# A change to a kernel

A Trainium2 kernel in raw Bass. Each change is traced through the code before it is run; then its result is given, and at the end why.

## The inputs

From the reference program:

~~~python
D_MODEL = 1024
BATCH = 1
SEQ = 512
DEPTH = 1
CHUNK = 64
HEAD_DIM = 64
D_MIX = D_MODEL
LRU_WIDTH = D_MIX // 2
LRU_BLOCKS = LRU_WIDTH // HEAD_DIM
LRU_BLOCK_DIM = LRU_WIDTH // LRU_BLOCKS
CONV_WIDTH = 4
LRU_C = 8.0
SWA_HEADS = D_MIX // 4 // HEAD_DIM
SWA_KV_HEADS = max(SWA_HEADS // 2, 1)
SWA_GROUP = SWA_HEADS // SWA_KV_HEADS
SWA_WIDTH = SWA_HEADS * HEAD_DIM
WINDOW = 128
SWA_NW = WINDOW // CHUNK
SB_HEADS = D_MIX // 4 // HEAD_DIM
SB_WIDTH = SB_HEADS * HEAD_DIM
SB_BLOCK = 128
SPLIT_SIZES = (LRU_WIDTH, LRU_WIDTH, SWA_WIDTH, SWA_KV_HEADS * HEAD_DIM, SWA_KV_HEADS * HEAD_DIM, SB_WIDTH, SB_WIDTH, SB_WIDTH)
PROJ_WIDTH = sum(SPLIT_SIZES)
NUM_BUCKETS = 32
MAX_DISTANCE = 128
N_EXPERTS = 32
TOP_K = 4
D_EXPERT = D_MODEL
SWIGLU_ALPHA = 1.702
SWIGLU_LIMIT = 7.0
MOE_BLOCK = 256
DN_ALPHA = (2 * DEPTH) ** 0.25
DN_BETA = (8 * DEPTH) ** -0.25
LN_EPS = 1e-5
RMS_EPS = 1e-6
kernel_name = 'hybrid_lru_swa_stickbreak_moe_deepnorm'
def setup_inputs(seed: int = 0) -> dict:
    key = jax.random.key(seed)
    k = jax.random.split(key, 32)
    L, D = DEPTH, D_MODEL
    def nrm(i, shape, scale):
        return scale * jax.random.normal(k[i], shape, jnp.float32)
    u = jax.random.uniform(k[31], (L, LRU_WIDTH), jnp.float32, 0.9, 0.999)
    a0 = u ** (1.0 / LRU_C)
    lru_lambda = jnp.log(a0) - jnp.log1p(-a0)
    return {
        'x': nrm(0, (BATCH, SEQ, D), 1.0),
        'ln_in_g': 1.0 + nrm(1, (D,), 0.02),
        'ln_in_b': nrm(2, (D,), 0.02),
        'rel_bias': nrm(3, (NUM_BUCKETS, SWA_HEADS), 0.5),
        'w_in': nrm(4, (L, D, PROJ_WIDTH), D ** -0.5),
        'b_in': nrm(5, (L, PROJ_WIDTH), 0.01),
        'conv_w': nrm(6, (L, CONV_WIDTH, LRU_WIDTH), CONV_WIDTH ** -0.5),
        'conv_b': nrm(7, (L, LRU_WIDTH), 0.01),
        'w_rg_a': nrm(8, (L, LRU_BLOCKS, LRU_BLOCK_DIM, LRU_BLOCK_DIM), LRU_BLOCK_DIM ** -0.5),
        'b_rg_a': nrm(9, (L, LRU_WIDTH), 0.01),
        'w_rg_x': nrm(10, (L, LRU_BLOCKS, LRU_BLOCK_DIM, LRU_BLOCK_DIM), LRU_BLOCK_DIM ** -0.5),
        'b_rg_x': nrm(11, (L, LRU_WIDTH), 0.01),
        'lru_lambda': lru_lambda,
        'sinks': nrm(12, (L, SWA_HEADS), 0.5),
        'grp_gain': 1.0 + nrm(13, (L, D_MIX), 0.02),
        'w_out': nrm(14, (L, D_MIX, D), DN_BETA * D_MIX ** -0.5),
        'b_out': nrm(15, (L, D), 0.01),
        'ln1_g': 1.0 + nrm(16, (L, D), 0.02),
        'ln1_b': nrm(17, (L, D), 0.02),
        'w_router': nrm(18, (L, D, N_EXPERTS), D ** -0.5),
        'b_router': nrm(19, (L, N_EXPERTS), 0.01),
        'w_exp_in': nrm(20, (L, N_EXPERTS, D, 2 * D_EXPERT), D ** -0.5),
        'b_exp_in': nrm(21, (L, N_EXPERTS, 2 * D_EXPERT), 0.01),
        'w_exp_out': nrm(22, (L, N_EXPERTS, D_EXPERT, D), DN_BETA * D_EXPERT ** -0.5),
        'b_exp_out': nrm(23, (L, N_EXPERTS, D), 0.01),
        'ln2_g': 1.0 + nrm(24, (L, D), 0.02),
        'ln2_b': nrm(25, (L, D), 0.02),
    }
def setup_inputs(seed=0):
    import zlib
    import numpy as np
    out = dict(_drawn_inputs(seed))
    spreads = {}
    factors = {'b_rg_a': 24.066,
     'b_rg_x': 8.0,
     'sinks': 7.746,
     'grp_gain': 3.163,
     'b_out': 3.976,
     'b_router': 3.049,
     'b_exp_in': 8.0,
     'b_exp_out': 8.0,
     'ln2_g': 8.094,
     'ln2_b': 7.99}
    for name, (base, spread) in spreads.items():
        noise = np.random.default_rng([zlib.crc32(name.encode()), seed]).standard_normal(out[name].shape)
        drawn = base * np.exp(spread * noise) if base else spread * noise
        out[name] = jnp.asarray(drawn.astype(out[name].dtype))
    for name, factor in factors.items():
        out[name] = (out[name] * factor).astype(out[name].dtype)
    return out
~~~

## The kernel

This version passes the check below. Parts that the changes do not touch are left out, as marked.

~~~python
import math
from contextlib import ExitStack
import concourse.bass as bass
import numpy as np
from concourse import mybir
F32 = mybir.dt.float32
F32R = mybir.dt.float32r
BF16 = mybir.dt.bfloat16
I32 = mybir.dt.int32
ALU = mybir.AluOpType
ACT = mybir.ActivationFunctionType
AX = mybir.AxisListType
P = 128
SEQ = 512
D = 1024
NT = SEQ // P
KD = D // P
LRU_TILES = 4
CHUNK = 64
NCH = SEQ // CHUNK
BKT = 32
NREL = 192
E = 32
TOPK = 4
F = 1024
SLOTS = 128
ALPHA_DN = 2.0 ** 0.25
LN_EPS = 1e-5
RMS_EPS = 1e-6
# ... lines 30 to 33 left out
def most_over():
    best = 0
    for k in range(1, MORE_PER_EXPERT + 1):
        n = min(E, SEQ * TOPK // (SLOTS * k + 1))
        left = min(SEQ * TOPK - n * (SLOTS * k + 1), SEQ) if n < E else 0
        best = max(best, n * k + max(left - 1, 0) // SLOTS)
# ... lines 40 to 42 left out
PARTS = 4
CW = 2048
# ... lines 45 to 55 left out
C_STRICT = C_TRI + P
C_ONES = C_STRICT + P
C_IOTA = C_ONES + P
C_REL = C_IOTA + P
C_ESEL = C_REL + NREL
# ... lines 61 to 68 stand in the diff
V_BA = V_CONVB + 4
V_BX = V_BA + 4
# ... lines 71 to 74 left out
V_LNB = V_LNG + KD
NVEC = V_LNB + KD
KEYS = [512, 384, 256, 128]
KOFF = [0, 512, 896, 1152]
KALL = 1280
# ... lines 80 to 92 left out
def constant_table():
# ... lines 94 to 100 left out
    c[:BKT, C_REL:C_REL + NREL] = t5_buckets()[None, :] == np.arange(BKT)[:, None]
    c[:3 * E, C_ESEL:C_ESEL + E] = (np.arange(3 * E) % E)[:, None] == np.arange(E)[None, :]
# ... lines 103 to 119 stand in the diff
def hybrid_layer(nc, t, out):
    ctx = ExitStack()
    with ctx:
        def sem(name):
            return ctx.enter_context(nc.semaphore(name))
# ... lines 125 to 131 left out
        psum = ctx.enter_context(nc.psum_tensor("banks", [P, 8, 512], F32))
        cst = sb("cst", [P, NCONST])
# ... lines 134 to 141 left out
        strict = cst[:, C_STRICT:C_STRICT + P]
        ones = cst[:, C_ONES:C_ONES + P]
        mix = ExitStack()
        def mb(name, shape, dt=F32):
            return sb(name, shape, dt, mix)
# ... lines 147 to 156 left out
        qbd = mb("qbd", [P, 2, NCH, P])
        kdup = mb("kdup", [P, 2, CHUNK + SEQ])
        vdup = mb("vdup", [P, NT, 2, P])
        vshift = mb("vshift", [P, NT, 2, P])
        zl = mb("zl", [P, 2, KALL])
# ... lines 162 to 169 left out
        tmp = mb("tmp", [P, SEQ])
# ... lines 171 to 184 left out
        esink = mb("esink", [P, 16])
        w_rt = mb("w_rt", [P, KD, E])
# ... lines 187 to 192 stand in the diff
        best = mb("best", [P, NT])
# ... lines 194 to 200 stand in the diff
        scaled = [sbq[:, 2 * i:2 * i + 2, :].rearrange("p a s -> p (a s)") for i in range(2)]
# ... lines 202 to 208 stand in the diff
        rel_in, row_in, wide_in = sem("rel_in"), sem("row_in"), sem("wide_in")
        rel_ready, rel_copied, rel_out = sem("rel_ready"), sem("rel_copied"), sem("rel_out")
# ... lines 211 to 219 left out
        job_ready, job_copied = sem("job_ready"), sem("job_copied")
# ... lines 221 to 223 left out
        w_exp, w_ready = sem("w_exp"), sem("w_ready")
        av_ready, av_copied = sem("av_ready"), sem("av_copied")
        kdup_ready, vshift_ready = sem("kdup_ready"), sem("vshift_ready")
# ... lines 227 to 234 stand in the diff
        bsrc_in, bparts_ready, bsrc_free = sem("bsrc_in"), sem("bparts_ready"), sem("bsrc_free")
        h1_out = sem("h1_out")
        acc_scaled, acc_out = sem("acc_scaled"), sem("acc_out")
        h1T_ready, h1T_copied = sem("h1T_ready"), sem("h1T_copied")
        rt_in, rt_ready = sem("rt_in"), sem("rt_ready")
        top_ready, top_exp, hot_ready, rank_sums = sem("top_ready"), sem("top_exp"), sem("hot_ready"), sem("rank_sums")
# ... lines 241 to 256 left out
        with mix, nc.Block() as block:
            @block.sync
            def _(sp):
                for i in range(NT):
                    sp.dma_start(x[:, i, :], t["x"][P * i:P * i + P, :]).then_inc(x_in[i], 16)
                for g in range(MIX_CHUNKS):
                    if g == 1:
                        sp.wait_ge(param_in, 16)
                    if g >= MIX_RAW:
                        sp.wait_ge(job_ready, DONE_WITH[g - MIX_RAW])
                    sp.dma_start(mixer_raw(g), mixer_chunk(g)).then_inc(mix_in[g % MIX_RAW], 16)
                for q in list(range(MIX_RAW, RAW)) + list(range(MIX_RAW)):
                    if q == MIX_RAW:
                        sp.wait_ge(lru_out, LRU_TILES)
                    elif q == 0:
                        sp.wait_ge(out_ready, NT)
                    sp.dma_start(raw[:, q, :], t["w_exp_in"][0, P * q:P * q + P, :]).then_inc(raw_in[q], 16)
                for i in range(NT):
                    sp.wait_ge(h1_ready, i + 1)
                    sp.dma_start(h1_dram[P * i:P * i + P, :], x[:, i, :]).then_inc(h1_out, 16)
                for i in range(NT):
                    sp.wait_ge(acc_scaled, i + 1)
                    sp.dma_start(acc_dram[P * i:P * i + P, :], scaled[i]).then_inc(acc_out, 16)
                sp.dma_start(acc_dram[SEQ:SEQ + P, :], scaled_pad).then_inc(acc_out, 16)
            @block.scalar
            def _(act):
                act.dma_start(vec[:, :], t["channel_params"]).then_inc(param_in, 16)
                act.dma_start(cst[:, :], t["constants"]).then_inc(cst_in, 16)
# ... lines 285 to 294 left out
                act.activation(rstd[:, :], rstd[:, :], ACT.Sqrt).then_inc(std_ready, 1)
                act.wait_ge(small_ready, 1)
                act.activation(sp_b[:, :], sp_a[:, :], ACT.Exp, scale=-1.0).then_inc(sp_exp, 1)
                act.wait_ge(param_in, 16)
                for k in range(KD):
                    act.wait_ge(hT_ready, k + 1)
                    act.activation(hT[:, k, :], psum[:, k, :], ACT.Identity, scale=vec[:, V_LNG + k:V_LNG + k + 1],
                                   bias=vec[:, V_LNB + k:V_LNB + k + 1]).then_inc(hT_copied, 1)
# ... lines 303 to 308 left out
                def job(name):
                    n = JOB[name]
                    bank = psum[:, n % 4, :]
                    act.wait_ge(job_ready, n + 1)
                    kind, c = name[:-1], int(name[-1]) if name[-1].isdigit() else 0
                    if kind == "bq":
                        for b in range(2):
                            r = slice(64 * b, 64 * b + 64)
                            last = act.activation(sbq[r, 2 * c + b, :], bank[r, :], ACT.Identity, scale=0.125,
                                                  bias=q8[r, 2 + c:3 + c])
                    elif kind == "bk":
                        last = act.activation(sbk[:, c, :], bank, ACT.Identity,
                                              bias=vec[:, V_BIN + 14 + c:V_BIN + 15 + c])
# ... lines 322 to 326 left out
                    elif kind == "sq":
                        for b in range(2):
                            r = slice(64 * b, 64 * b + 64)
                            last = act.activation(qbd[r, c, :, 64 * b:64 * b + 64],
                                                  bank[r, :].rearrange("p (c q) -> p c q", c=NCH), ACT.Identity,
                                                  scale=0.125, bias=q8[r, c:c + 1])
                    elif name == "sk":
                        for j in range(2):
                            r = slice(64 * j, 64 * j + 64)
                            last = act.activation(kdup[r, j, CHUNK:CHUNK + SEQ], bank[r, :], ACT.Identity,
                                                  bias=vec[r, V_BIN + 10:V_BIN + 11])
# ... lines 338 to 341 left out
                    elif kind == "x":
                        last = act.activation(conv_in[:, c, 3:3 + SEQ], bank, ACT.Identity,
                                              bias=vec[:, V_BIN + c:V_BIN + c + 1])
                    elif kind == "g":
                        last = act.activation(y[:, c, :], bank, ACT.Gelu_apprx_tanh,
                                              bias=vec[:, V_BIN + 4 + c:V_BIN + 5 + c])
                    elif kind == "w":
# ... lines 349 to 354 stand in the diff
                            r = slice(64 * b, 64 * b + 64)
                            src = bank[r, :].rearrange("p (c b q) -> p c b q", b=2, q=CHUNK)
# ... lines 357 to 359 left out
                    else:
# ... lines 361 to 369 stand in the diff
                            act.wait_ge(res_ready, 1)
                        job(n)
                    elif what == "z":
                        act.wait_ge(z_ready, n + 1)
                        if n:
                            act.wait_ge(sums_used, n)
                            act.wait_ge(w_ready, n)
# ... lines 377 to 383 left out
                        act.activation(lg, lg, ACT.Ln, bias=1.0).then_inc(z_logs, 1)
                    elif what == "s":
                        act.wait_ge(sums_used, n + 1)
                        act.activation(z, z, ACT.Exp).then_inc(w_exp, 1)
                    elif what == "a" and n % 2:
                        act.wait_ge(av_ready, n // 2 + 1)
                        act.activation(y[:, 6 + n // 2, :], psum[:, 7, :], ACT.Copy).then_inc(av_copied, 1)
                    elif what == "lru" and n == 0:
# ... lines 392 to 396 left out
                        for c in range(LRU_TILES):
                            if c == 0:
                                act.drain()
                                act.wait_ge(conv_ready, LRU_TILES)
                                act.wait_ge(job_ready, JOB["r7"] + 1)
                            act.activation(conv_in[:, c, 0:SEQ], t_a[:, c, :], ACT.Tanh, scale=pos_hs[:, c:c + 1],
                                           bias=pos_hs[:, c:c + 1])
                            act.drain()
                            act.activation(t_a[:, c, :], t_a[:, c, :], ACT.Exp, scale=neg_hs[:, c:c + 1],
                                           bias=neg_hs[:, c:c + 1]).then_inc(lru_exp, 1)
                    elif what == "lru" and n == 1:
                        for c in range(LRU_TILES):
                            act.wait_ge(lru_om, c + 1)
                            act.activation(conv_in[:, c, 0:SEQ], conv_in[:, c, 0:SEQ], ACT.Sqrt,
                                           scale=0.25).then_inc(lru_sqrt, 1)
                    elif what == "window":
                        act.wait_ge(win_max, 1)
                        for m in range(16):
                            act.activation(prob[:, m, :], prob[:, m, :], ACT.Exp, bias=nmx[:, m:m + 1],
                                           accum_out=psums[:, m:m + 1])
                        for j in range(2):
# ... lines 418 to 449 stand in the diff
                        act.activation(rstd[:, i:i + 1], rstd[:, i:i + 1], ACT.Sqrt).then_inc(std1_ready, 1)
# ... lines 451 to 458 left out
            def _(pool):
# ... lines 460 to 471 left out
                pool.drain()
# ... lines 473 to 489 stand in the diff
                        for k in range(m, 3):
                            rows = slice(E * k, E * k + E)
                            pool.drain()
                            pool.tensor_tensor(bsrc[rows, :], bsrc[rows, :], parts[rows, :], ALU.subtract)
# ... lines 494 to 499 stand in the diff
                pool.wait_ge(yn_ready, KD)
# ... lines 501 to 505 left out
            def _(dve):
# ... lines 507 to 514 left out
                dve.tensor_scalar(rstd[:, :], mv[:, :, 1], LN_EPS, None, ALU.add).then_inc(var_ready, 1)
# ... lines 516 to 542 left out
                for n in (11, 9, 7, 5, 3, 1):
                    dve.tensor_tensor(sp_c[:, :], sp_c[:, :], sp_b[:, :], ALU.mult)
                    dve.drain()
                    dve.tensor_scalar(sp_c[:, :], sp_c[:, :], 1.0 / n, None, ALU.add)
                    dve.drain()
                dve.tensor_tensor(sp_c[:, :], sp_c[:, :], sp_a[:, :], ALU.mult)
                dve.drain()
                dve.scalar_tensor_tensor(sp_d[:, :], sp_c[:, :], 2.0, sp_d[:, :], ALU.mult, ALU.add)
# ... lines 551 to 567 stand in the diff
                        dve.scalar_tensor_tensor(lg, z, 0.0, lg, ALU.max, ALU.add)
                        dve.drain()
                        for b in range(NT):
                            blk = lg[:, KOFF[b]:KOFF[b] + P]
                            last = dve.tensor_tensor(blk, blk, strict, ALU.mult)
# ... lines 573 to 578 left out
                    elif (what, n) == ("job", "sk"):
                        dve.wait_ge(job_copied, JOB["sk"] + 1)
                        dve.tensor_copy(kdup[64:128, 0, :], kdup[0:64, 0, :])
                        dve.tensor_copy(kdup[0:64, 1, :], kdup[64:128, 1, :]).then_inc(kdup_ready, 1)
                    elif (what, n) == ("job", "sv"):
                        dve.wait_ge(job_copied, JOB["sv"] + 1)
                        dve.tensor_copy(vshift[64:128, :, :, :], vdup[0:64, :, :, :])
                        dve.tensor_copy(vshift[0:64, 1:NT, :, :], vdup[64:128, 0:NT - 1, :, :]).then_inc(vshift_ready, 1)
                    elif what == "job" and n[0] == "x":
                        c = int(n[1])
                        dve.wait_ge(job_copied, JOB[n] + 1)
# ... lines 590 to 597 left out
                    elif what == "window":
# ... lines 599 to 602 left out
                        dve.wait_ge(job_copied, JOB["w3"] + 1)
# ... lines 604 to 622 left out
                    elif what == "lru" and n == 0:
                        for c in range(LRU_TILES):
# ... lines 625 to 628 left out
                            dve.scalar_tensor_tensor(conv_in[:, c, 0:SEQ], tmp[:, :], 1.0, conv_in[:, c, 0:SEQ],
                                                     ALU.add, ALU.mult).then_inc(lru_om, 1)
                            dve.drain()
                    elif what == "lru" and n == 1:
# ... lines 633 to 636 left out
                        for c in range(LRU_TILES):
                            dve.tensor_tensor_scan(xc[:, c, :], t_a[:, c, :], t_x[:, c, :], 0.0, ALU.mult, ALU.add)
                        dve.wait_ge(res_ready, 1)
                        for i in range(NT):
                            dve.scalar_tensor_tensor(x[:, i, :], x[:, i, :], ALPHA_DN, bout_b[:, :], ALU.mult, ALU.add)
                    elif what == "lru" and n == 2:
# ... lines 643 to 655 stand in the diff
                    for n in range(2):
                        r = x[:, i, 512 * n:512 * n + 512]
                        last = dve.tensor_tensor(r, r, psum[:, 2 * (i % 2) + n, :], ALU.add)
# ... lines 659 to 665 left out
                    dve.tensor_scalar(rstd[:, i:i + 1], mv[:, i, 1:2], LN_EPS, None, ALU.add).then_inc(var1_ready, 1)
# ... lines 667 to 672 left out
                    dve.drain()
                    dve.tensor_tensor(x[:, i, :], x[:, i, :], shift_b, ALU.add).then_inc(h1_ready, 1)
# ... lines 675 to 680 stand in the diff
                    dve.tensor_reduce(top[:, :, k], left[:, :, :], AX.X, ALU.max)
                    dve.drain()
# ... lines 683 to 687 left out
                    dve.tensor_reduce(best[:, :], cand[:, :, :], AX.X, ALU.max)
                    dve.drain()
                    dve.tensor_tensor(pick[:, k, :, :], cand[:, :, :], best[:, :].unsqueeze(2).broadcast_to([P, NT, E]),
                                      ALU.is_equal)
                    dve.drain()
# ... lines 693 to 699 stand in the diff
                                  ALU.subtract).then_inc(top_ready, 1)
                dve.wait_ge(top_exp, 1)
                dve.tensor_reduce(gsum[:, :], top[:, :, :], AX.X, ALU.add)
                dve.drain()
                dve.reciprocal(gsum[:, :], gsum[:, :])
# ... lines 705 to 723 left out
            def _(pe):
# ... lines 725 to 735 left out
                def job(name):
                    n = JOB[name]
                    bank = psum[:, n % 4, :]
                    if n >= 4:
                        pe.wait_ge(job_copied, n - 3)
                    if name[0] == "r":
# ... lines 742 to 744 left out
                        pe.matmul(bank, wrg[:, c // 2, c % 2, :], xc[:, c // 2, :], start=True,
                                  stop=True).then_inc(job_ready, 1)
                        return
                    if name[0] == "w":
                        pe.wait_ge(kdup_ready, 1)
                        for i in range(4):
# ... lines 751 to 756 stand in the diff
                        pe.wait_ge(win_prob, 1)
                        for i in range(4):
                            last = pe.transpose(bank[:, P * i:P * i + P], prob[:, 4 * int(name[1]) + i, :], ident)
                        last.then_inc(job_ready, 1)
                        return
                    if name[0] == "v":
                        pe.wait_ge(vshift_ready, 1)
                        pe.wait_ge(job_copied, JOB[f"t{name[1]}"] + 1)
# ... lines 765 to 769 left out
                        last.then_inc(job_ready, 1)
# ... lines 771 to 774 left out
                    if name[:2] in ("bv", "sv"):
                        tiles, lo, width, row = (range(2 * half, 2 * half + 2), 0, 256, 128) if name[0] == "b" else (
# ... lines 777 to 786 left out
                    last.then_inc(job_ready, 1)
                def logits(h):
                    pe.wait_ge(job_copied, JOB["bk1"] + 1)
# ... lines 790 to 797 left out
                def suffix_sums(h):
                    pe.wait_ge(sp_ready, h + 1)
                    for j in range(NT):
                        base = 256 if j == 3 else 0
                        for b in range(j, NT):
                            o = psum[:, 4 + min(j, 2), base + P * (b - j):base + P * (b - j) + KEYS[b]]
# ... lines 804 to 816 stand in the diff
                    if h == 2:
                        pe.wait_ge(av_copied, 1)
                    for b in range(NT):
                        last = pe.matmul(psum[:, 7, P * b:SEQ], vpad[:, b, h, :], z[:, KOFF[b]:KOFF[b] + KEYS[b]],
                                         start=(h % 2 == 0 and b == 0), stop=(h % 2 == 1 and b == NT - 1))
                    if h % 2:
                        last.then_inc(av_ready, 1)
                for what, n in STEPS:
                    if what == "job":
                        job(n)
                    elif what == "z":
                        logits(n)
                    elif what == "s":
# ... lines 830 to 840 stand in the diff
                    for c in range(4):
# ... lines 842 to 865 left out
                pe.wait_ge(yn_ready, KD)
# ... lines 867 to 877 left out
                route(3)
# ... lines 879 to 888 stand in the diff
            return sb(name, shape, dt, ex)
        hi = eb("hi", [P, PARTS, CW], F32R)
        lo = eb("lo", [P, PARTS, CW], F32R)
# ... lines 892 to 921 left out
        hi_done, chunk_used = sem("hi_done"), sem("chunk_used")
# ... lines 923 to 931 left out
        with ex, nc.Block() as block:
            @block.sync
            def _(sp):
                def load(src, turn, c0):
# ... lines 936 to 939 left out
                    sp.wait_ge(lo_done, stream(turn, c0) - (RAW - 1))
                    sp.dma_start(dst, src).then_inc(raw_in[s], 16)
# ... lines 942 to 959 left out
                sp.wait_ge(scattered, 16 * E)
                sp.wait_ge(over_ready, 1)
                more = sp.value_load(ov_int[0:1, OVER:OVER + 1], min_val=0, max_val=OVER)
                with sp.If(more > 0):
# ... lines 964 to 972 left out
                    sp.wait_ge(scattered, 16 * (E + OVER))
                    sp.nop()
            @block.scalar
            def _(act):
                def part(turn, c0):
                    act.wait_ge(raw_in[c0 % RAW], raw_full(turn, c0))
                    if c0 >= PARTS:
                        act.wait_ge(chunk_used, stream(turn, c0) - (PARTS - 1))
                    act.activation(hi[:, c0 % PARTS, :], raw[:, c0 % RAW, :], ACT.Copy).then_inc(hi_done, 1)
                def x_part(v):
                    act.wait_ge(xT_ready, v + 1)
                    act.activation(x_hi[:, :, :], psum[:, 6:8, :].rearrange("p a (b s) -> p (a b) s", s=SLOTS),
                                   ACT.Copy).then_inc(x_hi_done, 1)
# ... lines 986 to 989 left out
                def sigmoid(v):
                    act.wait_ge(glu_ready, v + 1)
                    act.activation(sig[:, :], glu[:, :], ACT.Sigmoid, scale=SW_ALPHA).then_inc(sig_ready, 1)
                def scale_y(v, col):
                    act.wait_ge(y_ready, v + 1)
# ... lines 995 to 1002 stand in the diff
                    part(0, q)
                a_part(0)
# ... lines 1005 to 1030 left out
            def _(pool):
                def held():
                    pool.sem_inc(pool_steps, 1)
                def pick(v, e, base=None):
# ... lines 1035 to 1047 left out
                    pool.tensor_copy(tok[:, :, 1:2], cst[:, C_ONES:C_ONES + NT].unsqueeze(2)).then_inc(sel_ready, 1)
# ... lines 1049 to 1059 left out
                def scatter(v, col):
# ... lines 1061 to 1063 left out
                    pool.indirect_dma_start(acc_dram, bass.IndirectOffsetOnAxis(ap=dst_row[:, col:col + 1], axis=0),
                                            ye[:, :], None, compute_op=ALU.add).then_inc(scattered, 16)
# ... lines 1066 to 1106 left out
            def _(dve):
# ... lines 1108 to 1113 left out
                def slots(v):
                    dve.wait_ge(slots_picked, v + 1)
                    if not is_first(v):
                        dve.wait_ge(gathered, 16 * v)
                    if not isinstance(v, int) or v >= 3:
                        dve.wait_ge(scattered, 16 * (v - 2))
                    if not is_first(v):
                        dve.tensor_copy(dst_row[:, 2:3], dst_row[:, 1:2])
                        dve.tensor_copy(slot_gate[:, 2:3], slot_gate[:, 1:2])
                        dve.drain()
                        dve.tensor_copy(dst_row[:, 1:2], dst_row[:, 0:1])
                        dve.tensor_copy(slot_gate[:, 1:2], slot_gate[:, 0:1])
                        dve.drain()
                    dve.tensor_copy(slot_gate[:, 0:1], psum[:, 4, 2:3])
                    dve.tensor_copy(src_row[:, :], psum[:, 4, 0:1])
                    dve.tensor_scalar(slot_f[:, 0:1], psum[:, 4, 1:2], -1.0, 1.0, ALU.mult, ALU.add)
                    dve.drain()
                    dve.tensor_tensor(slot_f[:, 1:2], slot_f[:, 0:1], cst[:, C_DUMP:C_DUMP + 1], ALU.mult)
                    dve.drain()
                    dve.tensor_tensor(dst_row[:, 0:1], slot_f[:, 1:2], psum[:, 4, 0:1], ALU.add)
                    dve.drain()
                    dve.tensor_copy(slot_f[:, 2:3], slot_f[:, 1:2]).then_inc(slots_ready, 1)
                def x_part(v):
                    dve.wait_ge(x_hi_done, v + 1)
                    dve.tensor_tensor(x_lo[:, :, :], psum[:, 6:8, :].rearrange("p a (b s) -> p (a b) s", s=SLOTS),
                                      x_hi[:, :, :].bitcast(F32), ALU.subtract).then_inc(x_lo_done, 1)
# ... lines 1140 to 1154 left out
                def over_list():
                    dve.tensor_scalar(extra[:, :], count[:, :], float(SLOTS), None, ALU.is_gt)
                    for k in range(2, MORE_PER_EXPERT + 1):
                        dve.drain()
                        dve.scalar_tensor_tensor(extra[:, :], count[:, :], float(SLOTS * k), extra[:, :], ALU.is_gt,
                                                 ALU.add)
                    dve.memset(e_one[:, :], 1.0)
                    dve.drain()
                    dve.tensor_tensor_scan(reach[:, :], e_one[:, :], extra[:, :], 0.0, ALU.mult, ALU.add)
                    dve.drain()
                    n_at = cst[:, C_IOTA:C_IOTA + OVER].unsqueeze(2).broadcast_to([P, OVER, E])
                    to = reach[:, :].unsqueeze(1).broadcast_to([P, OVER, E])
                    dve.tensor_copy(ov_int[:, OVER:OVER + 1], reach[:, E - 1:E])
                    dve.tensor_tensor(ov_hot[:, :, :], to, n_at, ALU.is_gt)
                    dve.tensor_tensor(extra[:, :], reach[:, :], extra[:, :], ALU.subtract)
                    dve.drain()
                    begin = extra[:, :].unsqueeze(1).broadcast_to([P, OVER, E])
                    dve.tensor_tensor(ov_tmp[:, :, :], begin, n_at, ALU.is_le)
                    dve.drain()
                    dve.tensor_tensor(ov_hot[:, :, :], ov_hot[:, :, :], ov_tmp[:, :, :], ALU.mult)
                    dve.drain()
                    e_down = cst[:, C_EIOTA:C_EIOTA + E].unsqueeze(1).broadcast_to([P, OVER, E])
                    dve.tensor_tensor(ov_tmp[:, :, :], ov_hot[:, :, :], e_down, ALU.mult)
                    dve.drain()
                    dve.tensor_reduce(ov_e[:, :], ov_tmp[:, :, :], AX.X, ALU.add)
                    dve.tensor_reduce(ov_base[:, 0:OVER], ov_hot[:, :, :], AX.X, ALU.add)
                    dve.drain()
                    dve.scalar_tensor_tensor(ov_int[:, 0:OVER], ov_base[:, 0:OVER], float(E), ov_e[:, :], ALU.mult,
                                             ALU.subtract)
                    dve.tensor_tensor(ov_tmp[:, :, :], n_at, begin, ALU.subtract)
                    dve.drain()
                    dve.tensor_scalar(ov_tmp[:, :, :], ov_tmp[:, :, :], 1.0, float(SLOTS), ALU.add, ALU.mult)
                    dve.tensor_scalar(ov_e[:, :], ov_base[:, 0:OVER], -2.0 * SEQ, 2.0 * SEQ, ALU.mult, ALU.add)
                    dve.drain()
                    dve.tensor_tensor(ov_tmp[:, :, :], ov_tmp[:, :, :], ov_hot[:, :, :], ALU.mult)
                    dve.drain()
                    dve.tensor_reduce(ov_base[:, 0:OVER], ov_tmp[:, :, :], AX.X, ALU.add)
                    dve.drain()
                    dve.tensor_tensor(ov_base[:, 0:OVER], ov_base[:, 0:OVER], ov_e[:, :], ALU.add)
                    dve.drain()
                    dve.memset(ov_base[:, OVER:OVER + 1], 0.0).then_inc(over_ready, 1)
# ... lines 1196 to 1206 stand in the diff
                        x_part(1)
                    part(0, q)
                a_part(0)
                with dve.Fori(1, E) as i:
# ... lines 1211 to 1215 left out
                    x_part(i + 1)
                    for c in range(IN_CHUNKS + AHEAD, EXP_CHUNKS + AHEAD):
                        part(i - 1, begins(1) + c)
# ... lines 1219 to 1224 stand in the diff
                    with dve.Fori(0, OVER) as n:
                        dve.wait_ge(scattered, 16 * (E + n))
                        slots(E + 1 + n)
                        x_part(E + 1 + n)
# ... lines 1229 to 1406 left out
~~~

## The check

Each version is built for the chip and then run in the instruction-level simulator with its race detector on. The run must end, and the outputs must be finite and agree with the reference within bounds. A version can fail by a data race, a semaphore race, a deadlock, NaN or inf, wrong values, a read of memory that it has not written, or a refusal by the build. The simulator fills memory that was never written with NaN and refuses most reads of bytes that still belong to an earlier tile. The race detector takes semaphore waits and drains, with what follows from them, as order. Queue order serves between TensorE's matmuls and transposes, except in the row-tile case below; on another engine it does not order a compute instruction's write after an earlier compute instruction's read, whatever the distance. It also counts as data races, when nothing orders them, two engines on one PSUM bank and 32-partition quadrant, reads included; two matmuls from different row tiles of one tiling mode into one bank and quadrant; and two Pool instructions in which different Q7 cores both read or both write the same 16 partitions, the cores being counted from each operand's start partition. A wait on an engine's compute instruction covers its earlier compute instructions. Most reads of SBUF or PSUM bytes last written under another tensor's name are refused, padding included.

## Change 1, to the kernel above

~~~diff
--- before.py
+++ after.py
@@ -61,8 +61,8 @@
 C_EIOTA = C_ESEL + E + 1
 C_TOK = C_EIOTA + E
 C_DUMP = C_TOK + NT
-C_PART = C_DUMP + 1
-NCONST = C_PART + 1
+C_EPS = C_DUMP + 1
+NCONST = C_EPS + 1
 V_BIN = 0
 V_CONVW = 18
 V_CONVB = V_CONVW + 16
@@ -103,17 +103,18 @@
     c[:, C_EIOTA:C_EIOTA + E] = E - np.arange(E)[None, :]
     c[:, C_TOK:C_TOK + NT] = p + P * np.arange(NT)[None, :]
     c[:, C_DUMP] = SEQ + np.arange(P)
-    c[:, C_PART] = np.arange(P)
+    c[:, C_EPS] = RMS_EPS
     return c
-GROUPS = [(256, (4, 5)), (512, (0, 1, 2, 3)), (256, (6, 7))]
+GROUPS = [(512, (0, 1, 2, 3)), (256, (4, 5)), (256, (6, 7))]
 def jobs(*names):
     return [("job", name) for name in names]
 STEPS = (jobs("x0", "x1", "x2", "x3", "bq0", "r0", "r1", "r2", "r3", "bq1", "r4", "r5", "r6", "r7", "bk0", "bk1")
          + [("z", 0)] + jobs("bv0") + [("lru", 0)] + jobs("bv1") + [("s", 0)] + jobs("sq0") + [("a", 0)]
          + [("z", 1)] + jobs("sq1", "sk") + [("lru", 1), ("s", 1)] + jobs("sv") + [("a", 1)]
-         + [("z", 2)] + jobs("w0", "w1", "w2", "w3", "g0") + [("window", 0), ("s", 2)] + jobs("g1") + [("a", 2)]
-         + [("z", 3)] + jobs("g2", "t0", "t1", "t2", "t3", "g3") + [("s", 3)] + jobs("v0", "v1", "v2", "v3")
-         + [("lru", 2), ("squares", 0), ("a", 3)])
+         + [("z", 2)] + jobs("w0", "w1", "w2", "w3", "g0") + [("window", 0), ("s", 2)] + jobs("g1", "g2") + [("a", 2)]
+         + [("z", 3)] + jobs("g3", "t0", "t1", "t2", "t3") + [("lru", 2), ("squares", 0), ("s", 3)]
+         + jobs("q0", "v0", "v1", "v2", "v3") + [("norm", 0), ("squares", 1)] + jobs("q1") + [("a", 3), ("norm", 1)]
+         + [("squares", 2)] + jobs("q2") + [("norm", 2)])
 JOBS = [name for what, name in STEPS if what == "job"]
 JOB = {name: n for n, name in enumerate(JOBS)}
 DONE_WITH = [max(JOB[name] for name in names) + 1 for names in IN_JOBS]
@@ -187,6 +188,9 @@
         b_rt = mb("b_rt", [1, E])
         left = mb("left", [P, NT, E])
         hot = mb("hot", [P, NT, E])
+        hot_b = mb("hot_b", [P, NT, E], BF16)
+        strict_b = mb("strict_b", [P, P], BF16)
+        ones_b = mb("ones_b", [P, P], BF16)
         cand = mb("cand", [P, NT, E])
         pick = mb("pick", [P, TOPK, NT, E])
         top = mb("top", [P, NT, TOPK])
@@ -194,7 +198,7 @@
         gsum = mb("gsum", [P, NT])
         prob = affine[:, :, :].rearrange("p a (b c) -> p (a b) c", c=P)
         t_a, t_x = (raw[:, s, :].rearrange("p (c s) -> p c s", c=LRU_TILES) for s in (MIX_RAW, MIX_RAW + 1))
-        rinv = qbd[:, :, :, :].rearrange("p a b c -> p (a b c)")[:, 0:3 * SEQ].rearrange("p (g s) -> p g s", g=3)
+        rms = [kdup[:, 0, 0:SEQ], kdup[:, 1, 0:SEQ], tmp[:, :]]
         squares = [conv_in[:, c, 0:SEQ] for c in range(4)]
         squares += [vshift[:, 2 * c:2 * c + 2, :, :].rearrange("p a b c -> p (a b c)") for c in range(2)]
         squares += [sbk[:, c, :] for c in range(2)]
@@ -202,7 +206,7 @@
         scaled += [vpad[:, 2 * i:2 * i + 2, :, :].rearrange("p a b c -> p (a b c)") for i in range(2)]
         scaled_pad = xc[:, 0:2, :].rearrange("p a b -> p (a b)")
         h1T = hT
-        bsrc = zl[0:3 * E, :, :].rearrange("p a b -> p (a b)")[:, 0:3 * F // 2]
+        bsrc = qbd[0:3 * E, :, :, :].rearrange("p a b c -> p (a b c)")[:, 0:3 * F // 2]
         x_in = [sem(f"x_in{i}") for i in range(NT)]
         cst_in = sem("cst_in")
         param_in = sem("param_in")
@@ -227,8 +231,7 @@
         conv_ready = sem("conv_ready")
         win_max, win_exp, win_prob = sem("win_max"), sem("win_exp"), sem("win_prob")
         lru_exp, lru_om, lru_sqrt, lru_out = sem("lru_exp"), sem("lru_om"), sem("lru_sqrt"), sem("lru_out")
-        y_sq, ss_ready, ms_ready, rms_ready, yn_ready = (
-            sem("y_sq"), sem("ss_ready"), sem("ms_ready"), sem("rms_ready"), sem("yn_ready"))
+        y_sq, yn_ready = sem("y_sq"), sem("yn_ready")
         out_ready, out_added = sem("out_ready"), sem("out_added")
         var1_ready, std1_ready, h1_ready = sem("var1_ready"), sem("std1_ready"), sem("h1_ready")
         ln1_in = sem("ln1_in")
@@ -349,6 +352,9 @@
                         last = act.activation(prob[:, 4 * c:4 * c + 4, :], bank.rearrange("p (m k) -> p m k", m=4), ACT.Copy)
                     elif kind == "t":
                         last = act.activation(prob[:, 4 * c:4 * c + 4, :], bank.rearrange("p (m k) -> p m k", m=4), ACT.Copy)
+                    elif kind == "q":
+                        last = act.activation(rms[c], bank, ACT.Sqrt, scale=1.0 / GROUPS[c][0],
+                                              bias=cst[:, C_EPS:C_EPS + 1])
                     elif kind == "v":
                         j = c // 2
                         for b in range(2):
@@ -361,9 +367,14 @@
                         dst = (t_a if c % 2 == 0 else t_x)[:, c // 2, :]
                         last = act.activation(dst, bank, ACT.Tanh, scale=0.5, bias=half_b[:, c:c + 1])
                     last.then_inc(job_copied, 1)
-                def root(g):
-                    act.wait_ge(ms_ready, g + 1)
-                    act.activation(rinv[:, g, :], rinv[:, g, :], ACT.Sqrt).then_inc(rms_ready, 1)
+                def load_biases(h):
+                    for m in range(3):
+                        lo, hi = (0, 1536) if h == 0 else (1536, 3072)
+                        for name, a, b in (("b_exp_in", 0, 2 * F), ("b_exp_out", 2 * F, 3 * F)):
+                            u, v = max(lo, a), min(hi, b)
+                            if u < v:
+                                act.dma_start(bsrc[E * m:E * m + E, u - lo:v - lo], t[name][:, u - a:v - a])\
+                                   .then_inc(bsrc_in, 16)
                 for what, n in STEPS:
                     if what == "job":
                         if n == "w0":
@@ -418,32 +429,17 @@
                             last = act.activation(esink[:, 8 * j:8 * j + 8], nmx[:, 8 * j:8 * j + 8], ACT.Exp,
                                                   bias=vec[:, V_SINK + j:V_SINK + j + 1])
                         last.then_inc(win_exp, 1)
+                        load_biases(0)
                     elif what == "squares":
                         act.drain()
-                        for c in [4, 5, 0, 1, 2, 3]:
-                            if c < 4:
+                        for c in GROUPS[n][1]:
+                            if n == 0:
                                 act.wait_ge(lru_out, c + 1)
                             act.activation(squares[c], y[:, c, :], ACT.Square).then_inc(y_sq, 1)
-                        root(0)
-                        root(1)
-                act.drain()
-                for c in [6, 7]:
-                    act.activation(squares[c], y[:, c, :], ACT.Square).then_inc(y_sq, 1)
-                root(2)
+                act.wait_ge(bsrc_free, 1)
+                load_biases(1)
                 act.dma_start(gain_b, wide(t["ln1_g"])).then_inc(ln1_in, 16)
                 act.dma_start(shift_b, wide(t["ln1_b"])).then_inc(ln1_in, 16)
-                act.wait_ge(w_ready, 4)
-                act.wait_ge(av_ready, 2)
-                for h in range(2):
-                    if h:
-                        act.wait_ge(bsrc_free, 1)
-                    for m in range(3):
-                        lo, hi = (0, 1536) if h == 0 else (1536, 3072)
-                        for name, a, b in (("b_exp_in", 0, 2 * F), ("b_exp_out", 2 * F, 3 * F)):
-                            u, v = max(lo, a), min(hi, b)
-                            if u < v:
-                                act.dma_start(bsrc[E * m:E * m + E, u - lo:v - lo], t[name][:, u - a:v - a])\
-                                   .then_inc(bsrc_in, 16)
                 for i in range(NT + 1):
                     if i < NT:
                         act.wait_ge(var1_ready, i + 1)
@@ -473,17 +469,8 @@
                 for i in range(NT):
                     last = pool.tensor_tensor(x[:, i, :], x[:, i, :], shift_b, ALU.add)
                 last.then_inc(res_ready, 1)
-                for h in range(4):
-                    pool.wait_ge(w_exp, h + 1)
-                    for b in range(NT):
-                        blk = z[:, KOFF[b]:KOFF[b] + P]
-                        last = pool.affine_select(out=blk, in_=blk, compare_op=ALU.is_gt, fill=0.0, base=0,
-                                                  pattern=[[1, P]], channel_multiplier=-1)
-                    last.then_inc(w_ready, 1)
-                done = 0
-                for h in range(2):
-                    done += 3 if h == 0 else 6
-                    pool.wait_ge(bsrc_in, 16 * done)
+                def split_biases(h):
+                    pool.wait_ge(bsrc_in, 16 * (3 if h == 0 else 9))
                     parts = bias_parts[:, 1536 * h:1536 * h + 1536]
                     pool.tensor_copy(parts, bsrc)
                     for m in range(1, 3):
@@ -494,6 +481,16 @@
                             pool.drain()
                             last = pool.tensor_copy(parts[rows, :], bsrc[rows, :])
                     last.then_inc(bsrc_free, 1)
+                    pool.drain()
+                for h in range(4):
+                    pool.wait_ge(w_exp, h + 1)
+                    for b in range(NT):
+                        blk = z[:, KOFF[b]:KOFF[b] + P]
+                        last = pool.affine_select(out=blk, in_=blk, compare_op=ALU.is_gt, fill=0.0, base=0,
+                                                  pattern=[[1, P]], channel_multiplier=-1)
+                    last.then_inc(w_ready, 1)
+                    if h >= 2:
+                        split_biases(h - 2)
                 pool.drain()
                 pool.memset(rank[:, :, E:E + 1], -1.0)
                 pool.memset(gate[:, :, E:E + 1], 0.0)
@@ -551,17 +548,13 @@
                 dve.drain()
                 dve.tensor_scalar(pos_hs[:, :], sp_d[:, :], 4.0, None, ALU.mult)
                 dve.tensor_scalar(neg_hs[:, :], sp_d[:, :], -4.0, None, ALU.mult).then_inc(small_ready, 1)
-                def mean_square(g):
-                    dve.wait_ge(ss_ready, g + 1)
-                    dve.tensor_scalar(rinv[:, g, :], psum[:, g, :], 1.0 / GROUPS[g][0], RMS_EPS, ALU.mult,
-                                      ALU.add).then_inc(ms_ready, 1)
                 def group_norm(g):
-                    dve.wait_ge(rms_ready, g + 1)
-                    dve.reciprocal(rinv[:, g, :], rinv[:, g, :])
+                    dve.wait_ge(job_copied, JOB[f"q{g}"] + 1)
+                    dve.reciprocal(rms[g], rms[g])
                     dve.drain()
                     for c in GROUPS[g][1]:
                         dve.scalar_tensor_tensor(y[:, c, :], y[:, c, :], vec[:, V_GAIN + c:V_GAIN + c + 1],
-                                                 rinv[:, g, :], ALU.mult, ALU.mult).then_inc(yn_ready, 1)
+                                                 rms[g], ALU.mult, ALU.mult).then_inc(yn_ready, 1)
                 for what, n in STEPS:
                     if what == "z":
                         dve.wait_ge(z_logs, n + 1)
@@ -643,13 +636,8 @@
                         dve.wait_ge(job_copied, JOB["g3"] + 1)
                         for c in range(LRU_TILES):
                             dve.tensor_tensor(y[:, c, :], y[:, c, :], xc[:, c, :], ALU.mult).then_inc(lru_out, 1)
-                    elif what == "squares":
-                        for g in range(2):
-                            mean_square(g)
-                        for g in range(2):
-                            group_norm(g)
-                mean_square(2)
-                group_norm(2)
+                    elif what == "norm":
+                        group_norm(n)
                 dve.wait_ge(ln1_in, 32)
                 for i in range(NT):
                     dve.wait_ge(out_ready, i + 1)
@@ -675,6 +663,8 @@
                 dve.wait_ge(rt_ready, 1)
                 dve.tensor_copy(left[:, :, :], psum[:, 6, 0:NT * E].rearrange("p (i e) -> p i e", e=E))
                 dve.memset(hot[:, :, :], 0.0)
+                dve.tensor_copy(strict_b[:, :], strict)
+                dve.tensor_copy(ones_b[:, :], ones)
                 dve.drain()
                 eiota = cst[:, C_EIOTA:C_EIOTA + E].unsqueeze(1).broadcast_to([P, NT, E])
                 for k in range(TOPK):
@@ -693,7 +683,7 @@
                     dve.tensor_tensor(hot[:, :, :], hot[:, :, :], pick[:, k, :, :], ALU.add)
                     dve.scalar_tensor_tensor(left[:, :, :], pick[:, k, :, :], NEG, left[:, :, :], ALU.mult, ALU.add)
                     dve.drain()
-                dve.memset(best[:, 0:1], 0.0).then_inc(hot_ready, 1)
+                dve.tensor_copy(hot_b[:, :, :], hot[:, :, :]).then_inc(hot_ready, 1)
                 dve.tensor_tensor(gsum[:, :], top[:, :, 0], top[:, :, 0], ALU.max)
                 dve.drain()
                 dve.tensor_tensor(top[:, :, :], top[:, :, :], gsum[:, :].unsqueeze(2).broadcast_to([P, NT, TOPK]),
@@ -751,6 +741,14 @@
                             j, c = divmod(4 * int(name[1]) + i, NCH)
                             last = pe.matmul(bank[:, P * i:P * i + P], qbd[:, j, c, :],
                                              kdup[:, j, CHUNK * c:CHUNK * c + P], start=True, stop=True)
+                        last.then_inc(job_ready, 1)
+                        return
+                    if name[0] == "q":
+                        g = int(name[1])
+                        tiles = GROUPS[g][1]
+                        pe.wait_ge(y_sq, sum(len(GROUPS[i][1]) for i in range(g + 1)))
+                        for c in tiles:
+                            last = pe.matmul(bank, ones, squares[c], start=(c == tiles[0]), stop=(c == tiles[-1]))
                         last.then_inc(job_ready, 1)
                         return
                     if name[0] == "t":
@@ -804,13 +802,6 @@
                             last = pe.matmul(o, tri if b == j else ones, lg[:, KOFF[b]:KOFF[b] + KEYS[b]],
                                              start=(b == j), stop=(b == NT - 1))
                     last.then_inc(sums_ready, 1)
-                def square_sums(g):
-                    tiles = GROUPS[g][1]
-                    before = sum(len(GROUPS[i][1]) for i in range(g))
-                    for n, c in enumerate(tiles):
-                        pe.wait_ge(y_sq, before + n + 1)
-                        last = pe.matmul(psum[:, g, :], ones, squares[c], start=(n == 0), stop=(n == len(tiles) - 1))
-                    last.then_inc(ss_ready, 1)
                 def values(h):
                     pe.wait_ge(w_ready, h + 1)
                     pe.wait_ge(job_copied, JOB["bv1"] + 1)
@@ -830,11 +821,6 @@
                         suffix_sums(n)
                     elif what == "a":
                         values(n)
-                    elif what == "squares":
-                        pe.wait_ge(job_copied, len(JOBS))
-                        square_sums(0)
-                        square_sums(1)
-                square_sums(2)
                 def project(i):
                     if i >= 2:
                         pe.wait_ge(out_added, i - 1)
@@ -879,10 +865,10 @@
                 pe.wait_ge(hot_ready, 1)
                 for i in range(NT):
                     for j in range(i + 1):
-                        pe.matmul(psum[:, 1, E * i:E * i + E], strict if j == i else ones, hot[:, j, :],
+                        pe.matmul(psum[:, 1, E * i:E * i + E], strict_b[:, :] if j == i else ones_b[:, :], hot_b[:, j, :],
                                   start=(j == 0), stop=(j == i))
                 for j in range(NT):
-                    last = pe.matmul(psum[:, 2, 0:E], ones, hot[:, j, :], start=(j == 0), stop=(j == NT - 1))
+                    last = pe.matmul(psum[:, 2, 0:E], ones_b[:, :], hot_b[:, j, :], start=(j == 0), stop=(j == NT - 1))
                 last.then_inc(rank_sums, 1)
         ex = ExitStack()
         def eb(name, shape, dt=F32):
@@ -995,8 +981,9 @@
                     act.wait_ge(scattered, 16 * v)
                     act.activation(ye[:, :].rearrange("p (a n) -> p a n", a=2), psum[:, 4:6, :], ACT.Copy,
                                    scale=slot_gate[:, col:col + 1]).then_inc(y_scaled, 1)
-                x_part(0)
                 for q in range(IN_CHUNKS + AHEAD):
+                    if q == PARTS:
+                        x_part(0)
                     if q == IN_CHUNKS:
                         sigmoid(0)
                         x_part(1)
@@ -1196,11 +1183,12 @@
                 dve.memset(dst_row[:, :], 0)
                 dve.memset(slot_gate[:, :], 0.0)
                 dve.drain()
-                slots(0)
-                over_list()
-                x_part(0)
                 for q in range(IN_CHUNKS + AHEAD):
-                    if q == 4:
+                    if q == 2:
+                        slots(0)
+                    if q == PARTS:
+                        x_part(0)
+                    if q == PARTS + 1:
                         slots(1)
                     if q == IN_CHUNKS:
                         swiglu(0)
@@ -1219,6 +1207,7 @@
                     a_part(i)
                 for c in range(AHEAD, OUT_CHUNKS):
                     part(0, begins(E) + c)
+                over_list()
                 dve.wait_ge(over_ready, 1)
                 more = dve.value_load(ov_int[0:1, OVER:OVER + 1], min_val=0, max_val=OVER)
                 with dve.If(more > 0):
~~~

### Trace

**1. Inventory.**
- Constants: `C_PART` becomes `C_EPS`, filled with `RMS_EPS`. `NCONST` is unchanged.
- `GROUPS` is reordered and `STEPS` gains `q0..q2`, two more `squares` and three `norm`.
- New buffers: `hot_b`, `strict_b`, `ones_b`, 256 B each per partition.
- `rms` lies on `kdup`/`tmp` (was `qbd`). `bsrc` moves from `zl` to `qbd`.
- Semaphores `ss_ready`, `ms_ready`, `rms_ready` go away.
- ACT: a `q` job, `load_biases(0)` in the window step, `load_biases(1)` after the steps.
- Pool: `split_biases` after rounds h=2 and h=3.
- DVE: `group_norm` per step, bf16 copies.
- PE: `q` jobs on bank n%4, bf16 rank matmuls.
- Expert phase: `x_part(0)`, `slots(0)`, `slots(1)` and `over_list` move.

**2. Sums of squares.** The bank is `psum[:, n % 4, :]`, and `pe.wait_ge(job_copied, n - 3)` frees it. The `y_sq` thresholds are 4, 4+2=6 and 8. ACT increments in GROUPS order: four for c=0..3, two for 4,5, two for 6,7. Each threshold meets exactly its own tiles. The result is sqrt(ss/N + eps), then `dve.reciprocal(rms[g], rms[g])`, equal to the old form. The bias column `cst[:, C_EPS:C_EPS + 1]` is [128,1] in SBUF, which is legal. It arrives with the constants that PE used for identity and `ones`, and ACT has waited on PE's results. The `cst_in` wait itself is on an unprinted line.

**3. Are the `squares` destinations free?**
- conv_in 0..3: ACT waits `lru_out` c+1. That DVE product follows lru 1, the last reader.
- `vshift`: PE reads it in v0..v3. `squares 1` comes after ACT's job v3, which waited `job_ready`.
- `sbk`: its last reader is logits(3), long before `("squares", 2)`. ACT has waited `z_ready` 4.
- The y sources 4..7 are written by ACT itself, and `act.drain()` opens each squares step.

All three destinations are released by named waits.

**4. Are the `rms` bytes free?** `kdup` is read by the w jobs, and ACT has waited w3's `job_ready` before q0. `tmp` is DVE scratch in lru. ACT's write at q2 follows `lru_out`, a later DVE instruction that covers the earlier ones. DVE reads after `job_copied, JOB[f"q{g}"] + 1`. The in-place write of y by `group_norm` follows that same ACT copy, so ACT's Square reads of y are covered. Tensor names are the same, so no read is refused for a foreign name.

**5. Cycle hunt through the tail of STEPS.**
- z3: ACT needs `w_ready` 3, which Pool increments before `split_biases(0)`.
- g3 is copied, then DVE `lru 2` makes `lru_out` 1..4, then ACT squares 0 makes `y_sq` 4.
- PE after t3 runs suffix_sums(3), needing `sp_ready` 4 from DVE z3, which precedes lru 2. DVE s3 gives `sums_used` 4 and ACT gives `w_exp` 4.
- q0 and v0..v3 are copied, then `squares 1` brings `y_sq` to 6, and q1 runs.
- a3 needs `w_ready` 4. Pool reaches h=3 after `split_biases(0)`, which waits `bsrc_in` 48. Those three DMAs were issued in the window step, before s2.
- `squares 2`, q2, norm 2: `yn_ready` reaches 4+2+2 = 8 = KD.

Every edge points backwards, so no deadlock appears here. The relative order of the weight-consuming jobs is unchanged, so `DONE_WITH` stays monotone if it was.

**6. Bias staging in `qbd`.** h=0 covers 0..1536: one slice for each m, 3 DMAs, 48. h=1 covers 1536..2048 and 0..1024 of the other tensor: 6 DMAs, total 144 = 16·9. No DMA of the second batch starts before `bsrc_free` 1, so the 48 wait cannot be met by others. 1536 of 2048 columns are used, all written. The removed waits `w_ready` 4 and `av_ready` 2 protected `zl`, no longer touched. The guard for `qbd` is that w3 finished: `win_max` follows DVE's `job_copied, JOB["w3"] + 1`, and ACT itself waited w3's `job_ready`. The zeroing of `qbd` precedes PE's reads through unprinted waits.

`bias_parts` is now written earlier. Its allocation is left out; it must survive into the expert phase, and nothing printed shows it sharing bytes.

**7. Pool core mapping.** `affine_select` starts at partition 0 and so does the first copy of `split_biases`. The row operations start at 32 or 64, so cores shift. The Trainium skill's GPSIMD page says consecutive Pool instructions do not order the cores. Each row operation is preceded by `pool.drain()`, and the one after `bsrc_free` separates the last row copy from round h=3 and the later memsets. That drain is what the move required.

**8. PSUM after the steps.** The removed `pe.wait_ge(job_copied, len(JOBS))` raises a question for `project` on banks 0..3. `pe.wait_ge(yn_ready, KD)` implies norm 2, which implies the q2 copy, the last job. ACT's bank 7 read at a3 is earlier on ACT. Covered.

**9. bf16 ranks.** 0/1 values are exact, and products accumulate in fp32 PSUM with counts up to 512. Both operands are BF16. `hot` is drained before `dve.tensor_copy(hot_b...).then_inc(hot_ready, 1)`, and `strict_b`/`ones_b` precede it on DVE, so the wait covers them. Growth is 768 B; the space total cannot be formed.

**10. Expert start.** PARTS = 4. ACT runs parts 0..3 with no `chunk_used` wait, then `x_part(0)`. DVE runs parts 0,1, `slots(0)`, parts 2,3, then `x_part(0)` on `x_hi_done` 1. ACT part 4 waits for `chunk_used` ≥ 1: PE chunk 0 needs x hi/lo and chunk 0, all available by then. DVE part 4 follows, then `slots(1)` before part 5. A PE that needed the second gather before finishing chunk 0 would lock, but PE's order is left out and nothing printed suggests it. `x_part(1)` at IN_CHUNKS still follows `slots(1)`.

**11. `over_list` at the end.** Is its output needed earlier? Expert E, prefetched by the last loop trip, is the dummy with `rank` -1 and `gate` 0. `ov_base[:, OVER]` set to zero looks like the carrier of the increment. SP waits `over_ready` only after `scattered, 16 * E`. DVE reaches `over_list` after its last `part`, waiting on no consumer of `over_ready`. Waits on Pool, PE and ACT are unprinted.

**12. Weighing.** No printed line gives a race, stall or wrong value. The riskiest access is the early DMA into `qbd`, closed by the w3 waits. Residual doubt lies in unseen `bias_parts` placement and PE's expert order. The forecast is a pass.

Verdict before the run: it passes the check (chance of passing: 80 in 100).

### Result

The version failed with a data race.

~~~text
RaceCondition: Single-core race (core 0)
WRITE(hi) without proper synchronization with prior op READ(x) that updates h1_out to 16, but this WRITE only waited on h1_out >= 0. The prior op is SDMA packets on HWDGE queue of SP (qSPDynamicHW) engines 0,1,2,3,4,5,6,7,8,9,10,11,12,13,14,15 (#23 on engine 0).
Prior Instruction I-88 :  SP DMACopy wait:S[h1_ready]>=1 out=[dt.float32@h1_dram_set:[[1024, 128], [1, 1024]]] in=[dt.float32@x_set:[[4096, 128], [1, 1024]]] queue=qSPDynamicHW mode=Copy oob_is_err=True cce_op=AluOpType.bypass single_packet=False ant_dge_precooked=True  update:S[h1_out]+=16
Current Instruction I-1854 : ACT Activation wait:S[raw_in1]>=16 out=[dt.float32r@hi_set+2048:[[8192, 128], [1, 2048]]] in=[dt.float32@raw_set+2048:[[12288, 128], [1, 2048]], 0, 1, 0] func=ActivationFunctionType.Copy  update:S[hi_done]++1
~~~

## Trying a fix

The message sets ACT's expert write of `hi`, I-1854, against SP's DMA I-88, which reads `x` to store it to `h1_dram` and later adds 16 to `h1_out`. The write waited only on `raw_in1`, and on no count of `h1_out`; `hi` evidently occupies bytes of `x`. Before the change ACT called `x_part(0)` first, whose `xT_ready` wait likely followed the gather and the stores. Moving it to `q == PARTS` lets parts 0 to 3 write first. A repair must make ACT wait for all stores: NT = 4, so 64. The `scaled` and `scaled_pad` stores are the same kind of late reader: NT + 1 DMAs, 80 on `acc_out`. Waiting ahead of the loop keeps the new order; DVE's `lo` likely follows through `hi_done`.

~~~diff
--- before.py
+++ after.py
@@ -982,4 +982,6 @@
                     act.activation(ye[:, :].rearrange("p (a n) -> p a n", a=2), psum[:, 4:6, :], ACT.Copy,
                                    scale=slot_gate[:, col:col + 1]).then_inc(y_scaled, 1)
+                act.wait_ge(h1_out, 16 * NT)
+                act.wait_ge(acc_out, 16 * (NT + 1))
                 for q in range(IN_CHUNKS + AHEAD):
                     if q == PARTS:
~~~

Both waits ask for the full printed counts, 64 and 80, so every store has finished reading before the first `hi` write. SP issues these stores in the first block without needing the expert phase, so no cycle arises. No buffer grows. The remaining risk is a second fault hidden behind this one, in the late `over_list` or in unprinted expert lines; `lo` also rests on an unprinted `hi_done` wait. A pass is likelier than not. Chance of passing: 79 in 100.

The patched version passed the check.

The run confirms that the reported race is gone and that no deadlock or other fault followed; the patched version was not run on a chip. The patch cures the fault, since ACT's first `hi` write now follows the finished stores. "A repair must make ACT wait" is too strong: a wait elsewhere that the write follows would serve. The `acc_out` wait, not proven necessary, gives up any overlap with those stores. The `xT_ready` and `lo` orderings were guesses at left-out lines.

## Why change 1 failed

The rule, from the Trainium skill's DMA page: of the values of a DMA's completion increment only the full one shows that it has finished, so an engine's write over its source bytes must come after it has finished, by a wait on that count or by other order. Before the change the only protection that the printed lines suggest was indirect: `x_part(0)` stood first on ACT, with its `act.wait_ge(xT_ready, v + 1)`. The chain from there back to `h1_out`, presumably through a gather from `h1_dram`, is on left-out lines. The same order is missing on a chip: a late store could send `hi` data into `h1_dram`. The failing version was not run on a chip.

The trace in hindsight. Step 10 went wrong. It noted "ACT runs parts 0..3 with no `chunk_used` wait, then `x_part(0)`" and then tested only for a stall. It did not ask whose bytes `hi` and `lo` reuse, and did not list the waits that the moved `x_part(0)` had given those first writes. Step 6 did ask about byte sharing across the phases, but only for `bias_parts`.

The printed code showed the risk: `with mix, nc.Block() as block:` closes the first stack, `hi = eb("hi", ...)` then allocates from `ex`, and SP's block ends with DMAs out of `x` and `scaled` that it does not wait for. The printed `part` waits on neither `h1_out` nor `acc_out`. Where `x` is allocated is left out, so the exact overlap had to be suspected.

Step 12's riskiest access, the DMA into `qbd`, was therefore the wrong one. Its "No printed line gives a race, stall or wrong value" and its forecast of a pass fell with step 10.

To carry over. When a change moves a waiting call behind the first writes to buffers that reuse an earlier phase's memory, list the waits it gave those writes, and check that those writes still come after the full count of every DMA that reads the old bytes, through their own wait or through other order.
